# A change to a kernel

A Trainium2 kernel in Tile for eight cores. Each change is traced through the code before it is run; then its result is given, and at the end why.

## The inputs

From the reference program:

~~~python
D_MODEL = 1024
BATCH = 1
SEQ = 2048
DEPTH = 1
CHUNK = 64
SB_BLOCK = 128
EPS = 1e-6
DN_HEADS = 4
DN_DK = 128
DN_DV = 128
DN_CONV = 4
SB_HEADS = 8
SB_DH = 64
DN_WIDTH = DN_HEADS * DN_DV
SB_WIDTH = SB_HEADS * SB_DH
N_BRANCH = 2
A_QKV1 = 2 * DN_HEADS * DN_DK + DN_WIDTH
A_Z1 = A_QKV1 + DN_WIDTH
A_B1 = A_Z1 + DN_HEADS
A_A1 = A_B1 + DN_HEADS
B_QKV1 = A_A1 + 3 * SB_WIDTH
B_Z1 = B_QKV1 + SB_WIDTH
G1 = B_Z1 + N_BRANCH * D_MODEL
PROJ_WIDTH = G1
kernel_name = 'hybrid_deltanet_stickbreaking_gated_merge'
_drawn_inputs = setup_float32
def setup_float32(seed: int = 0) -> dict:
    key = jax.random.key(0)
    ks = jax.random.split(key, 14)
    f32 = jnp.float32
    nl = DEPTH
    nrm = jax.random.normal
    x = nrm(ks[0], (BATCH, SEQ, D_MODEL), f32)
    norm_gain = 1.0 + 0.02 * nrm(ks[1], (nl, D_MODEL), f32)
    w_in = nrm(ks[2], (nl, D_MODEL, PROJ_WIDTH), f32) * D_MODEL ** -0.5
    b_gate = 0.02 * nrm(ks[3], (nl, N_BRANCH * D_MODEL), f32)
    conv_w = nrm(ks[4], (nl, DN_CONV, A_QKV1), f32) * DN_CONV ** -0.5
    a_log = jnp.log(jax.random.uniform(ks[5], (nl, DN_HEADS), f32, minval=1.0, maxval=16.0))
    dt = jnp.exp(jax.random.uniform(ks[6], (nl, DN_HEADS), f32,
                                    minval=math.log(1e-3), maxval=math.log(1e-1)))
    dt_bias = dt + jnp.log(-jnp.expm1(-dt))
    dn_out_gain = 1.0 + 0.02 * nrm(ks[7], (nl, DN_DV), f32)
    sb_q_gain = 1.0 + 0.02 * nrm(ks[8], (nl, SB_DH), f32)
    sb_k_gain = 1.0 + 0.02 * nrm(ks[9], (nl, SB_DH), f32)
    w_up_a = nrm(ks[10], (nl, DN_WIDTH, D_MODEL), f32) * DN_WIDTH ** -0.5
    w_up_b = nrm(ks[11], (nl, SB_WIDTH, D_MODEL), f32) * SB_WIDTH ** -0.5
    w_out = nrm(ks[12], (nl, D_MODEL, D_MODEL), f32) * D_MODEL ** -0.5
    return {'x': x, 'norm_gain': norm_gain, 'w_in': w_in, 'b_gate': b_gate, 'conv_w': conv_w,
            'a_log': a_log, 'dt_bias': dt_bias, 'dn_out_gain': dn_out_gain,
            'sb_q_gain': sb_q_gain, 'sb_k_gain': sb_k_gain, 'w_up_a': w_up_a,
            'w_up_b': w_up_b, 'w_out': w_out}
def setup_float32(seed=0):
    import zlib
    import numpy as np
    out = dict(_drawn_inputs(seed))
    spreads = {}
    factors = {'norm_gain': 4.413,
     'b_gate': 8.0,
     'a_log': 2.764,
     'dn_out_gain': 8.0,
     'sb_q_gain': 8.0,
     'sb_k_gain': 8.0}
    for name, (base, spread) in spreads.items():
        noise = np.random.default_rng([zlib.crc32(name.encode()), seed]).standard_normal(out[name].shape)
        drawn = base * np.exp(spread * noise) if base else spread * noise
        out[name] = __import__('jax').numpy.asarray(drawn.astype(out[name].dtype))
    for name, factor in factors.items():
        out[name] = (out[name] * factor).astype(out[name].dtype)
    return out
def setup_inputs():
    return {k: jnp.asarray(v).astype(jnp.bfloat16) for k, v in setup_float32(0).items()}
~~~

## The kernel

This version passes the check below. Parts that the changes do not touch are left out, as marked.

~~~python
import numpy as np
import ml_dtypes
import concourse.bass as bass
from concourse import mybir
from concourse.libnrt import (
    TRN2_NUM_CORES_PER_NODE as NODE,
    PhysicalAddress,
    get_dma_mask_from_physical,
    logical_to_physical_core_id,
)
BF = mybir.dt.bfloat16
F32 = mybir.dt.float32
A = mybir.ActivationFunctionType
OP = mybir.AluOpType
AX = mybir.AxisListType
GROUPS = [list(range(8))]
S, D = 2048, 1024
NT = 8
CB = 2056
CG = 4104
def input_shard_spec():
    return {"x": (None, ("core_a", "core_b", "hbm"), None)}
# ... lines 23 to 47 left out
def kernel(tc, ins, outs):
    nc = tc.nc
    PSUM = bass.MemoryType.PSUM
# ... lines 51 to 60 left out
    with contextlib.ExitStack() as es:
        P = es.enter_context(tc.tile_pool(name="big", bufs=1))
        W = es.enter_context(tc.tile_pool(name="work", bufs=2))
        PG = es.enter_context(tc.tile_pool(name="pg", bufs=3, space=PSUM))
        PB = es.enter_context(tc.tile_pool(name="pb", bufs=2, space=PSUM))
        PA = es.enter_context(tc.tile_pool(name="pa", bufs=2, space=PSUM))
        PT = es.enter_context(tc.tile_pool(name="pt", bufs=1, space=PSUM))
        early = contextlib.ExitStack()
        E = early.enter_context(tc.tile_pool(name="early", bufs=1))
        late = []
        EARLY = {"u", "wgT", "wgR", "wsT", "wsR", "dg", "prm", "tbb", "sqn", "actqk", "kbt", "dec", "qn"}
        LATE = {"rb", "oas", "wfin"}
        def t1(shape, dt, name):
            pool = E if name in EARLY else late[0] if name in LATE else P
            return pool.tile(shape, dt, name=name)
        def g3():
            return PG.tile([128, 4, 128], F32, name="g3", tag="pg")
# ... lines 78 to 82 left out
        C = {k: cbt[:, o:o + n] for k, (o, n) in off.items()}
        ident = C["ident"]
        W2 = w_in[0]
        def wcols(start, n):
            return W2[:, bass.ds(start, n)].rearrange("(k p) c -> p k c", p=128)
# ... lines 88 to 92 left out
        alb = t1([128, 2], BF, "alb")
        dng = t1([128, 128], BF, "dng")
        wgT = t1([128, 8, 384], BF, "wgT")
        wgR = t1([128, 8, 136], BF, "wgR")
# ... lines 97 to 121 left out
        xn = E.tile([128, 2, D], BF, name="xn", tag="e4")
# ... lines 123 to 125 left out
        ppn = PA.tile([128, 8], BF, name="ppn", tag="pa")
# ... lines 127 to 129 left out
        for t in range(2):
# ... lines 131 to 134 left out
            pt = PG.tile([128, 8, 128], BF, name="ptr", tag="pg")
# ... lines 136 to 138 left out
        xa = [P.tile([128, 8, 8, 128], BF, name="xa%d" % t, tag="xa%d" % t) for t in range(2)]
# ... lines 140 to 143 left out
        ppf = PA.tile([128, 128], BF, name="ppf", tag="pa")
        nc.tensor.transpose(ppf[:], prm[:], ident)
        nc.vector.tensor_copy(pf[:, 8:37], ppf[:, 8:37])
        def held(dst, src):
            one = dst
            while len(one.shape) > 2:
                one = one[:, 0]
            nc.gpsimd.tensor_copy(one[0:1, 0:1], xa[0][0:1, 0, 0, 0:1])
            nc.sync.dma_start(dst, src)
# ... lines 153 to 161 left out
        wgc = [P.tile([128, 8, 512], BF, name="wg%d" % c, tag="wg%d" % c) for c in range(4)]
# ... lines 163 to 170 left out
        for p in range(2):
            for b in range(3):
# ... lines 173 to 176 left out
                if p:
                    ph = PA.tile([128, 4], F32, name="ph", tag="pa")
# ... lines 179 to 184 left out
        cva = E.tile([128, 1024], F32, name="cva", tag="e4")
# ... lines 186 to 201 left out
        def norm(b, n):
            dst, on = ((qn, "o128"), (kn, "ones"))[b]
            sl = slice(512 * n, 512 * n + 512)
            pn = g3()
            nc.tensor.matmul(pn[:].rearrange("p a f -> p (a f)"), C[on], sqn[:, b, sl], start=True, stop=True)
            rr = W.tile([128, 512], F32, name="rr")
            nc.scalar.activation(rr[:], pn[:].rearrange("p a f -> p (a f)"), A.Ln, bias=epx[:, b:b + 1])
            nc.scalar.activation(rr[:], rr[:], A.Exp, scale=-0.5)
            (nc.vector if b else nc.gpsimd).tensor_tensor(dst[:, sl], actqk[:, b, sl], rr[:], OP.mult)
# ... lines 211 to 213 left out
        def vunit(t):
            j = t % 4
            if j == 0:
                pvs[t // 4] = PB.tile([128, 4, 128], F32, name="pv", tag="pb")
            pv = pvs[t // 4]
            for k in range(8):
                nc.tensor.matmul(pv[:, j, :], xa[t % 2][:, t // 2, k, :], wsR[:, k, :], start=(k == 0), stop=(k == 7))
            if j == 3:
                nc.vector.tensor_copy(vz[:, t - 3:t + 1, :], pv[:])
        qk = P.tile([128, S], BF, name="qk", tag="qk")
        kT = P.tile([64, S], BF, name="kT", tag="kT")
# ... lines 225 to 231 left out
        def qkproj(h, p, half):
            if half == 0:
                pqs[h, p] = PB.tile([128, 4, 128], F32, name="pq", tag="pb")
            pq = pqs[h, p]
            for k in range(4 * half, 4 * half + 4):
                nc.tensor.matmul(pq[:], wsT[:, k, :], xa[p][:, 4 * h:4 * h + 4, k, :], start=(k == 0), stop=(k == 7))
        def qkcopy(h, p):
            qr = qrs[h, p] = W.tile([128, 4, 128], F32, name="qr", bufs=4)
            nc.vector.tensor_copy(qr[:], pqs[h, p][:])
        def qksq(h, p):
            sq = qrs[h, p, "sq"] = W.tile([128, 4, 128], BF, name="sqb")
            nc.scalar.activation(sq[:], qrs[h, p][:], A.Square)
        def qkpn(h, p):
            pn = PA.tile([128, 4, 128], F32, name="pn", tag="pa")
            nc.tensor.matmul(pn[:], C["bd"], qrs[h, p, "sq"][:], start=True, stop=True)
            rr = qrs[h, p, "rr"] = W.tile([128, 4, 128], F32, name="rr")
            nc.scalar.activation(rr[:], pn[:], A.Ln, bias=epx[:, 1:2])
            nc.scalar.activation(rr[:], rr[:], A.Exp, scale=-0.5)
        def qkfin(h, p):
            dst = qkv[:, 4 * h:4 * h + 4, p, :]
            nc.vector.scalar_tensor_tensor(dst, qrs[h, p][:], qks[:, 0:1], qrs[h, p, "rr"][:], OP.mult, OP.mult)
            nc.sync.dma_start(ktv[:, 4 * h:4 * h + 4, p, :], dst[64:128])
        vp = t1([128, 16, 64], BF, "vp")
        def shifted(ps, h, stop):
            v8 = vz[:, 8 * h:8 * h + 8, 0:64]
            nc.tensor.matmul(ps[:], C["sh"], v8, start=True, stop=False)
            lo = 1 if h == 0 else 0
            nc.tensor.matmul(ps[:, lo:8, :], C["sh0"], vz[:, 8 * h + lo - 1:8 * h + 7, 0:64], start=False, stop=stop)
        def diffs(h):
            pd = PB.tile([128, 8, 64], F32, name="pd", tag="pb")
            shifted(pd, h, True)
            nc.vector.tensor_tensor(vp[:, 8 * h:8 * h + 8, :], pd[:], vz[:, 8 * h:8 * h + 8, 0:64], OP.subtract)
        zg = t1([128, NT, 128], BF, "zg")
        ba = t1([128, NT, 2], F32, "ba")
        for t0, n in ((0, 3), (3, 3), (6, 2)):
            pz = PB.tile([128, 3, 136], F32, name="pz", tag="pb")
# ... lines 268 to 272 left out
            nc.vector.tensor_copy(ba[:, t0:t0 + n, 1:2], pz[:, 0:n, bass.ds(132 + hd, 1)])
            nc.scalar.copy(zg[:, t0:t0 + n, :], pz[:, 0:n, 0:128])
            if t0 == 0:
                norm(1, 1)
        man2 = contextlib.ExitStack()
        man2.enter_context(tc.manual_schedule(engines={mybir.EngineType.PE, mybir.EngineType.DVE}))
        albf = t1([128, 2], F32, "albf")
        nc.vector.tensor_copy(albf[:], alb[:])
        negA = t1([128, 1], F32, "negA")
        nc.scalar.activation(negA[:], albf[:, 0:1], A.Exp)
        nc.vector.tensor_scalar_mul(negA[:], negA[:], -1.0)
        gg = t1([128, NT], F32, "gg")
        gx = t1([128, 2, NT], F32, "gx")
        beta = t1([128, NT], F32, "beta")
        nc.vector.tensor_scalar(gx[:, 0, :], ba[:, :, 1], albf[:, 1:2], None, OP.add)
        nc.vector.tensor_scalar_mul(gx[:, 1, :], gx[:, 0, :], -1.0)
        nc.vector.tensor_tensor(gx[:, 1, :], gx[:, 0, :], gx[:, 1, :], OP.min)
        nc.scalar.activation(gx[:, 1, :], gx[:, 1, :], A.Exp)
        nc.scalar.activation(gx[:, 1, :], gx[:, 1, :], A.Ln, bias=1.0)
        nc.vector.scalar_tensor_tensor(gg[:], gx[:, 0, :], 0.0, gx[:, 1, :], OP.max, OP.add)
        nc.vector.tensor_scalar_mul(gg[:], gg[:], negA[:, 0:1])
        nc.scalar.activation(beta[:], ba[:, :, 0], A.Exp, scale=-1.0)
        nc.vector.tensor_scalar(beta[:], beta[:], 1.0, None, OP.add)
        nc.vector.reciprocal(beta[:], beta[:])
        norm(0, 0)
        norm(0, 1)
        qkproj(0, 0, 0)
        qkproj(0, 0, 1)
        pgc = PA.tile([128, 3, NT], F32, name="pgc", tag="pa")
        nc.tensor.matmul(pgc[:, 0, :], triF, gg[:], start=True, stop=True)
        nc.tensor.matmul(pgc[:, 1, :], onesF, gg[:], start=True, stop=True)
        nc.tensor.matmul(pgc[:, 2, :], latF, gg[:], start=True, stop=True)
        tgf = E.tile([128, NT, 128], F32, name="tgf", tag="e4")
        tbb = t1([128, NT, 128], BF, "tbb")
        ngc = t1([128, NT], F32, "ngc")
        egs = t1([128, 3, NT], F32, "egs")
        bge = t1([128, NT], F32, "bge")
        b4 = [128, 4, 128]
        for n in range(2):
            tl = slice(4 * n, 4 * n + 4)
            nc.gpsimd.tensor_tensor(tbb[:, tl, :], ident.unsqueeze(1).to_broadcast(b4), beta[:, tl].unsqueeze(2).to_broadcast(b4), OP.mult)
            nc.vector.tensor_tensor(tgf[:, tl, :], triF.unsqueeze(1).to_broadcast(b4), gg[:, tl].unsqueeze(2).to_broadcast(b4), OP.mult)
            if n == 0:
                nc.vector.tensor_scalar_mul(ngc[:], pgc[:, 0, :], -1.0)
                nc.scalar.activation(egs[:], pgc[:], A.Exp)
        nc.vector.tensor_tensor(bge[:], beta[:], egs[:, 0, :], OP.mult)
        qkcopy(0, 0)
        egl = []
        dec = t1([128, NT, 128], BF, "dec")
        qd = t1([128, 1024], BF, "qd")
        kbt = t1([128, 1024], BF, "kbt")
        pgs = {}
        def dec_g(n):
            pg = pgs["g", n] = g3()
            nc.tensor.matmul(pg[:], onesF, tgf[:, 4 * n:4 * n + 4, :], start=True, stop=True)
            eg = W.tile([128, 512], BF, name="eg")
            nc.scalar.activation(eg[:], pg[:].rearrange("p a b -> p (a b)"), A.Exp)
            egl.append(eg)
            dm = W.tile([128, 4, 128], F32, name="dm", bufs=1)
            for j in range(4):
                t = 4 * n + j
                nc.vector.scalar_tensor_tensor(dm[:, j, :], pg[:, j, :], ngc[:, t:t + 1], C["neg"], OP.add, OP.add)
            nc.scalar.activation(dec[:, 4 * n:4 * n + 4, :], dm[:], A.Exp)
        def dec_b(n):
            sl = slice(512 * n, 512 * n + 512)
            pb = g3()
            nc.tensor.matmul(pb[:], C["ones"], tbb[:, 4 * n:4 * n + 4, :], start=True, stop=True)
            nc.vector.tensor_tensor(kbt[:, sl], kn[:, sl], pb[:].rearrange("p a b -> p (a b)"), OP.mult)
        MT = t1([128, NT, 128], BF, "MT")
        QK = t1([128, NT, 128], BF, "QK")
        Xc = P.tile([128, NT, 128], BF, name="Xc", tag="Xc")
        Yc = t1([128, NT, 128], BF, "Yc")
        def bc(m):
            return m.unsqueeze(1).to_broadcast([128, 4, 128])
        cls = {}
        def mask(n, l):
            cl = cls[n, l] = W.tile(b4, BF, name="cl%d" % n, bufs=3)
            (nc.vector if l < 3 else nc.gpsimd).tensor_tensor(cl[:], MT[:, 4 * n:4 * n + 4, :], bc(C["m%d" % l]), OP.mult)
        def mstart(n):
            tl = slice(4 * n, 4 * n + 4)
            pk = g3()
            for j in range(4):
                sl = slice(128 * (4 * n + j), 128 * (4 * n + j) + 128)
                nc.tensor.matmul(pk[:, j, :], kn[:, sl], kbt[:, sl], start=True, stop=True)
            nc.vector.tensor_tensor(MT[:, tl, :], pk[:], dec[:, tl, :], OP.mult)
            mask(n, 0)
            nc.vector.tensor_tensor(Yc[:, tl, :], bc(ident), cls[n, 0][:], OP.subtract)
        def mflip(n):
            tl = slice(4 * n, 4 * n + 4)
            px = PA.tile([128, 4, 128], BF, name="px", tag="pa")
            for j in range(4):
                nc.tensor.transpose(px[:, j, :], Yc[:, 4 * n + j, :], ident)
            nc.scalar.copy(Xc[:, tl, :], px[:])
            mask(n, 1)
        def qpart(n):
            tl = slice(4 * n, 4 * n + 4)
            pq = g3()
            for j in range(4):
                sl = slice(128 * (4 * n + j), 128 * (4 * n + j) + 128)
                nc.tensor.matmul(pq[:, j, :], kn[:, sl], qn[:, sl], start=True, stop=True)
            nc.vector.tensor_tensor(QK[:, tl, :], pq[:], dec[:, tl, :], OP.mult)
            sl = slice(512 * n, 512 * n + 512)
            nc.gpsimd.tensor_tensor(qd[:, sl], qn[:, sl], egl[n][:], OP.mult)
        def level(l, fill):
            fill = list(fill) + [()] * 4
            ITs = {}
            def run(k):
                for f in fill[k]:
                    f()
            for n in range(2):
                if l < 6:
                    mask(n, l + 1)
                pT = g3()
                for j in range(4):
                    nc.tensor.matmul(pT[:, j, :], cls[n, l][:, j, :], Xc[:, 4 * n + j, :], start=True, stop=True)
                IT = ITs[n] = W.tile(b4, BF, name="IT%d" % n)
                nc.vector.tensor_tensor(IT[:], bc(ident), pT[:], OP.subtract)
                run(n)
            for n in range(2):
                tl = slice(4 * n, 4 * n + 4)
                if l < 6:
                    pX = g3()
                    for j in range(4):
                        nc.tensor.matmul(pX[:, j, :], Yc[:, 4 * n + j, :], ITs[n][:, j, :], start=True, stop=True)
                    if n == 0:
                        nc.vector.tensor_copy(Xc[:, tl, :], pX[:])
                    else:
                        nc.scalar.copy(Xc[:, tl, :], pX[:])
                pY = g3()
                for j in range(4):
                    nc.tensor.matmul(pY[:, j, :], ITs[n][:, j, :], Yc[:, 4 * n + j, :], start=True, stop=True)
                nc.scalar.copy(Yc[:, tl, :], pY[:])
                run(2 + n)
        def rows(n):
            tl = slice(4 * n, 4 * n + 4)
            pt = PA.tile([128, 4, 256], BF, name="ptk", tag="pa")
            for j in range(4):
                t = 4 * n + j
                sl = slice(128 * t, 128 * t + 128)
                nc.tensor.transpose(pt[:, j, 0:128], kn[:, sl], ident)
                nc.tensor.transpose(pt[:, j, 128:256], actv[:, sl], ident)
            nc.vector.tensor_tensor(kg[:, tl, 0:128], pt[:, :, 0:128], bge[:, tl].unsqueeze(2).to_broadcast(b4), OP.mult)
            nc.vector.tensor_tensor(kg[:, tl, 128:256], pt[:, :, 128:256], beta[:, tl].unsqueeze(2).to_broadcast(b4), OP.mult)
            nc.vector.tensor_tensor(kd[:, tl, :], pt[:, :, 0:128], egs[:, 2, tl].unsqueeze(2).to_broadcast(b4), OP.mult)
        def solve_u(n):
            for t in (4 * n, 4 * n + 2):
                pw = PG.tile([128, 2, 256], F32, name="pw", tag="pg")
                for j in range(2):
                    nc.tensor.matmul(pw[:, j, :], Yc[:, t + j, :], kg[:, t + j, :], start=True, stop=True)
                nc.scalar.copy(wu[:, t:t + 2, :], pw[:])
        def solve_s(n):
            tl = slice(4 * n, 4 * n + 4)
            p2 = g3()
            for j in range(4):
                nc.tensor.matmul(p2[:, j, :], kd[:, 4 * n + j, :], wu[:, 4 * n + j, 128:256], start=True, stop=True)
            nc.scalar.copy(Bm[:, tl, :], p2[:])
            p1 = g3()
            for j in range(4):
                nc.tensor.matmul(p1[:, j, :], wu[:, 4 * n + j, 0:128], kd[:, 4 * n + j, :], start=True, stop=True)
            for j in range(4):
                t = 4 * n + j
                nc.vector.scalar_tensor_tensor(AT[:, t, :], ident, egs[:, 1, t:t + 1], p1[:, j, :], OP.mult, OP.subtract)
        def wtr(n):
            tl = slice(4 * n, 4 * n + 4)
            p3 = g3()
            for j in range(4):
                nc.tensor.matmul(p3[:, j, :], kg[:, 4 * n + j, 0:128], Yc[:, 4 * n + j, :], start=True, stop=True)
            nc.scalar.copy(wT[:, tl, :], p3[:])
        def chain(St, first, ts):
            for t in ts:
                if first and t == 0:
                    nc.vector.tensor_copy(St[:, 1, :], Bm[:, 0, :])
                    continue
                if not first and t == NT - 1:
                    break
                pS = PA.tile([128, 128], F32, name="pS", tag="pa")
                nc.tensor.matmul(pS[:], AT[:, t, :], St[:, t, :], start=True, stop=True)
                nc.vector.tensor_tensor(St[:, t + 1, :], pS[:], Bm[:, t, :], OP.add)
        oacc = t1([128, 16, 64], F32, "oacc")
        def sb_z(k0):
            pz = PB.tile([128, 2, 256], F32, name="psz", tag="pb")
# ... lines 454 to 459 left out
            else:
                nc.scalar.activation(sp[:, 14, :], pz[:, 0, :], A.Softplus)
                nc.scalar.activation(sp[:, 15, 0:128], pz[:, 1, 0:128], A.Softplus)
            k2 = C["kltq"].unsqueeze(1).to_broadcast([128, 2, 128])
            nc.gpsimd.tensor_tensor(sp[:, k0:k0 + 2, 0:128], sp[:, k0:k0 + 2, 0:128], k2, OP.mult)
        def sb_f(k0):
            pe = PB.tile([128, 2, 256], F32, name="pe", tag="pb")
            if k0 < 14:
                nc.tensor.matmul(pe[:], C["suf"], sp[:, k0:k0 + 2, :], start=True, stop=False)
                nc.tensor.matmul(pe[:, :, 128:256], C["ones"], sp[:, k0 + 1:k0 + 3, 0:128], start=False, stop=True)
                nc.scalar.activation(Fm[:, k0:k0 + 2, :], pe[:], A.Exp, scale=-1.0)
            else:
                nc.tensor.matmul(pe[:, 0, :], C["suf"], sp[:, 14, :], start=True, stop=False)
                nc.tensor.matmul(pe[:, 0, 128:256], C["ones"], sp[:, 15, 0:128], start=False, stop=True)
                nc.tensor.matmul(pe[:, 1, 0:128], C["suf"], sp[:, 15, 0:128], start=True, stop=True)
                nc.scalar.activation(Fm[:, 14, :], pe[:, 0, :], A.Exp, scale=-1.0)
                nc.scalar.activation(Fm[:, 15, 0:128], pe[:, 1, 0:128], A.Exp, scale=-1.0)
            k2 = C["kltq"].unsqueeze(1).to_broadcast([128, 2, 128])
            nc.vector.tensor_tensor(Fm[:, k0:k0 + 2, 0:128], Fm[:, k0:k0 + 2, 0:128], k2, OP.mult)
        def sb_av(h):
            po = PB.tile([128, 8, 64], F32, name="po", tag="pb")
            shifted(po, h, False)
            for j in range(8):
                b = 8 * h + j
                if b:
                    nc.tensor.matmul(po[:, j, :], Fm[:, b - 1, 128:256], vp[:, b - 1, :], start=False, stop=False)
                nc.tensor.matmul(po[:, j, :], Fm[:, b, 0:128], vp[:, b, :], start=False, stop=(j == 7))
            nc.vector.tensor_copy(oacc[:, 8 * h:8 * h + 8, :], po[:])
        gt = t1([128, 16, 256], BF, "gt")
        hbg = t1([128, 17], F32, "hbg")
        pgt = PT.tile([128, 2, 256], F32, name="pgt")
        def ghalf(m, t):
            pg = pgt[:, m % 2, :]
            for k in range(8):
                nc.tensor.matmul(pg[:, 128 * t:128 * t + 128], wgc[m // 4][:, k, 128 * (m % 4):128 * (m % 4) + 128], xT[t][:, k, :], start=(k == 0), stop=(k == 7))
            if t:
                nc.scalar.activation(gt[:, m, :], pg, A.Tanh, bias=hbg[:, m:m + 1], scale=0.5)
        def gate(m):
            ghalf(m, 0)
            ghalf(m, 1)
        def fn(f, *a):
            return lambda: f(*a)
        def vu(a, b):
            return [fn(vunit, t) for t in range(a, b)]
        dec_g(0)
        dec_b(0)
        qksq(0, 0)
        qkproj(0, 1, 0)
        dec_g(1)
        mstart(0)
        qkproj(0, 1, 1)
        dec_b(1)
        qkcopy(0, 1)
        mflip(0)
        qkpn(0, 0)
        qkproj(1, 0, 0)
        mstart(1)
        qkproj(1, 0, 1)
        mflip(1)
        qkfin(0, 0)
        qkcopy(1, 0)
        level(1, [[fn(qksq, 0, 1), fn(qkproj, 1, 1, 0)], [fn(qkpn, 0, 1), fn(qkproj, 1, 1, 1), fn(qkfin, 0, 1)], vu(0, 1), [fn(qkcopy, 1, 1)] + vu(1, 2)])
        level(2, [[fn(qksq, 1, 0)] + vu(2, 4), [fn(qkpn, 1, 0)] + vu(4, 5), [fn(qkfin, 1, 0)] + vu(5, 6), vu(6, 7)])
        level(3, [[fn(qksq, 1, 1)] + vu(7, 8), [fn(qkpn, 1, 1)] + vu(8, 10), [fn(qkfin, 1, 1)] + vu(10, 11), vu(11, 12)])
        level(4, [[fn(qpart, 0)] + vu(12, 13), vu(13, 14), [fn(qpart, 1)] + vu(14, 15), vu(15, 16)])
        early.close()
        late.append(es.enter_context(tc.tile_pool(name="late", bufs=1, reuse_waits="tile")))
        wfin = t1([128, 16, D], BF, "wfin")
        wua, wub, wo = wfin[:, 0:4, :], wfin[:, 4:8, :], wfin[:, 8:16, :]
        for w, nm in ((wub, "w_up_b"), (wua, "w_up_a"), (wo, "w_out")):
            nc.sync.dma_start(w, ins[nm][0].rearrange("(k p) c -> p k c", p=128))
        x1 = P.tile([128, 8, 1024], BF, name="x1", tag="xa1")
        kg = x1[:, 0:2, :].rearrange("p a (t f) -> p (a t) f", f=256)
        wu = x1[:, 2:4, :].rearrange("p a (t f) -> p (a t) f", f=256)
        kd, wT, AT, Bm = (x1[:, i, :].rearrange("p (t f) -> p t f", f=128) for i in range(4, 8))
        spF = P.tile([128, 2, 16, 256], BF, name="spF", tag="xa0")
        sp, Fm = spF[:, 0], spF[:, 1]
        def z(*ks):
            return [fn(sb_z, k) for k in ks]
        def f(*ks):
            return [fn(sb_f, k) for k in ks]
        def go(fs):
            for g in fs:
                g()
        level(5, [[fn(rows, 0)], [fn(diffs, 0)], [fn(rows, 1)], [fn(diffs, 1)] + z(0, 2)])
        level(6, [z(4), z(6), z(8), z(10)])
        solve_u(0)
        go(z(12))
        solve_u(1)
        go(z(14))
        solve_s(0)
        nc.vector.tensor_copy(hbg[0:1, :], sp[0:1, 15, 0:17])
        nc.vector.tensor_scalar_mul(hbg[:, 0:16], bgf, 0.5)
        nc.vector.memset(hbg[:, 16:17], 0.0)
        S1 = t1([128, NT + 1, 128], BF, "S1")
        solve_s(1)
        chain(S1, True, [0, 1])
        go(f(0))
        for t, k0 in ((2, 2), (3, 4), (4, 6), (5, 8), (6, 10), (7, 12)):
            chain(S1, True, [t])
            if t < 7:
                go(f(k0))
        Sg = t1([128, 8, 128], BF, "Sg")
        with tc.collective(replica_groups=GROUPS, shared_outs=[Sg[:]], sems=1) as cc:
            (recv,) = cc.sems
            inc = cc.remote_dma_broadcast_einops(Sg[:], S1[:, NT, :], remote_sem=recv, repeat="R p f -> S p R f")
            cc.wait_inc(recv, inc, acquire=[Sg[:]])
        go(f(12, 14))
        wtr(0)
        sb_av(0)
        wtr(1)
        sb_av(1)
        fm = t1([1, 1], F32, "fm")
        fi = t1([1, 1], mybir.dt.int32, "fi")
        nc.vector.tensor_reduce(fm[:], Fm[0:1, 1:15, 128:256], AX.XY, OP.max)
        nc.vector.tensor_scalar(fi[:], fm[:], 0.0, None, OP.is_gt)
        zh = P.tile([128, 2, 16, 64], BF, name="zh", tag="Yz")
        zt, zu = zh[:, 0], zh[:, 1]
        nc.scalar.activation(zu, vz[:, :, 64:128], A.Tanh, scale=0.5, bias=hbg[:, 16:17])
        nc.vector.scalar_tensor_tensor(zt, zu, 1.0, vz[:, :, 64:128], OP.add, OP.mult)
        th = zh[:, 1].rearrange("p (t a) f -> p t (a f)", a=2)
        nc.scalar.activation(th, zg[:], A.Tanh, scale=0.5, bias=hbg[:, 16:17])
        nc.vector.scalar_tensor_tensor(zg[:], th, 1.0, zg[:], OP.add, OP.mult)
        nc.gpsimd.tensor_tensor(zg[:], zg[:], dng[:].unsqueeze(1).to_broadcast([128, NT, 128]), OP.mult)
        for m in range(8, 8 + 5):
            gate(m)
        man2.close()
        man.close()
        ET = mybir.EngineType
        flag = nc.values_load(fi[0:1, 0:1], engines=[ET.PE, ET.Activation, ET.DVE], min_val=0, max_val=1)
        sFx = P.tile([128, 2, 16, 128], BF, name="sFx", tag="wg2")
        spx, Fx = sFx[:, 0], sFx[:, 1]
        with tc.If(flag > 0):
            for b in range(2, 16):
                for k0 in range(0, b - 1, 4):
                    n = min(4, b - 1 - k0)
                    pz = PB.tile([128, 4, 128], F32, name="pfz", tag="pb")
                    for j in range(n):
                        nc.tensor.matmul(pz[:, j, :], kT[:, 128 * (k0 + j):128 * (k0 + j) + 128], qk[0:64, 128 * b:128 * b + 128], start=True, stop=True)
                    nc.scalar.activation(spx[:, k0:k0 + n, :], pz[:, 0:n, :], A.Softplus)
                for k0 in range(0, b - 1, 4):
                    n = min(4, b - 1 - k0)
                    pe = PB.tile([128, 4, 128], F32, name="pfe", tag="pb")
                    nc.tensor.matmul(pe[:, 0:n, :], C["suf"], spx[:, k0:k0 + n, :], start=True, stop=True)
                    nc.scalar.activation(Fx[:, k0:k0 + n, :], pe[:, 0:n, :], A.Exp, scale=-1.0)
                pcar = PA.tile([128, 16], F32, name="pcar", tag="pa")
                for kb in range(b + 1):
                    st = spx[:, kb, :] if kb < b - 1 else sp[:, b - 1, 128:256] if kb == b - 1 else sp[:, b, 0:128]
                    nc.tensor.matmul(pcar[:], st, C["step"][:, 16 - kb:32 - kb], start=(kb == 0), stop=(kb == b))
                ce = W.tile([128, 16], F32, name="ce")
                nc.scalar.activation(ce[:], pcar[:], A.Exp, scale=-1.0)
                for k0 in range(0, b - 1, 8):
                    n = min(8, b - 1 - k0)
                    po = PB.tile([128, 8, 64], F32, name="pfo", tag="pb")
                    for j in range(n):
                        nc.tensor.matmul(po[:, j, :], Fx[:, k0 + j, :], vp[:, k0 + j, :], start=True, stop=True)
                    ow = W.tile([128, 8, 64], F32, name="ow", bufs=1)
                    nc.vector.tensor_tensor(ow[:, 0:n, :], po[:, 0:n, :], ce[:, k0:k0 + n].unsqueeze(2).to_broadcast([128, n, 64]), OP.mult)
                    orow = W.tile([128, 64], F32, name="orow", bufs=1)
                    nc.vector.tensor_reduce(orow[:], ow[:, 0:n, :].rearrange("p k d -> p d k"), AX.X, OP.add)
                    nc.vector.tensor_tensor(oacc[:, b, :], oacc[:, b, :], orow[:], OP.add)
        man = contextlib.ExitStack()
        man.enter_context(tc.manual_schedule(engines={ET.PE, ET.DVE, ET.Activation}))
        fill = [(m, t) for m in list(range(8 + 5, 16)) + list(range(8)) for t in range(2)]
        def filler(n=1):
            for _ in range(n):
                if fill:
                    ghalf(*fill.pop(0))
        S2 = P.tile([128, NT, 128], BF, name="S2", tag="Xc")
        oas = t1([128, 16, 128], BF, "oas")
        ss = t1([128, NT], F32, "sso")
        ro = t1([128, NT], F32, "ro")
        ob = P.tile([128, 16, 64], BF, name="ob", tag="kT")[:]
        rb = t1([128, 8, 2, 64], BF, "rb")
        ra = P.tile([128, 8, 2, 128], BF, name="ra", tag="qk")
        vns, pos = {}, {}
        def opv(n):
            tl = slice(4 * n, 4 * n + 4)
            pv = g3()
            for j in range(4):
                nc.tensor.matmul(pv[:, j, :], wT[:, 4 * n + j, :], S2[:, 4 * n + j, :], start=True, stop=True)
            vn = vns[n] = W.tile([128, 4, 128], BF, name="vn")
            nc.vector.tensor_tensor(vn[:], wu[:, tl, 128:256], pv[:], OP.subtract)
        def opo(n):
            po = pos[n] = g3()
            for j in range(4):
                t = 4 * n + j
                nc.tensor.matmul(po[:, j, :], qd[:, 128 * t:128 * t + 128], S2[:, t, :], start=True, stop=False)
                nc.tensor.matmul(po[:, j, :], QK[:, t, :], vns[n][:, j, :], start=False, stop=True)
            for j in range(4):
                jk = W.tile([128, 128], BF, name="jk")
                nc.scalar.activation(jk[:], po[:, j, :], A.Square, accum_out=ss[:, 4 * n + j:4 * n + j + 1])
        def oend(n):
            po = pos[n]
            tl = slice(4 * n, 4 * n + 4)
            nc.vector.tensor_scalar(ss[:, tl], ss[:, tl], 4.0 / 128, 4e-6, OP.mult, OP.add)
            nc.gpsimd.tensor_tensor(ro[:, tl], ss[:, tl], mh[:], OP.pow)
            for j in range(4):
                t = 4 * n + j
                nc.vector.scalar_tensor_tensor(oas[:, t, :], po[:, j, :], ro[:, t:t + 1], zg[:, t, :], OP.mult, OP.mult)
            if n == 0:
                nc.gpsimd.tensor_copy(oas[:, 8:12, :], oas[:, tl, :])
            else:
                nc.scalar.copy(oas[:, 12:16, :], oas[:, tl, :])
        def step(t):
            chain(S2, False, [t])
        nc.vector.tensor_scalar_mul(S2[:, 0, :], Sg[:, bass.ds(2 * hd, 1), :].rearrange("p o f -> p (o f)"), sf[:, 0:1])
        step(0)
        filler()
        step(1)
        nc.vector.scalar_tensor_tensor(ob, oacc[:], 0.5, zt, OP.mult, OP.mult)
        with tc.collective(replica_groups=GROUPS, shared_outs=[rb[:]], sems=1) as cc:
            i1 = cc.remote_dma_broadcast_einops(rb[:], ob, remote_sem=cc.sems[0], rearrange="R p (S t) f -> S p R t f", sizes={"S": 8, "t": 2})
            cc.wait_inc(cc.sems[0], i1, acquire=[rb[:]])
        filler()
        step(2)
        filler()
        opv(0)
        step(3)
        filler()
        step(4)
# ... lines 681 to 692 left out
        with tc.collective(replica_groups=GROUPS, shared_outs=[ra[:]], sems=1) as cc:
            i0 = cc.remote_dma_broadcast_einops(ra[:], oas[:], remote_sem=cc.sems[0], rearrange="R p (S t) f -> S p R t f", sizes={"S": 8, "t": 2})
            cc.wait_inc(cc.sems[0], i0, acquire=[ra[:]])
        filler(len(fill))
        ro4 = P.tile([128, 4, 2, 4, 128], BF, name="ro4", tag="wg2")
        rbS = ro4[:, 0].rearrange("p t c (h f) -> p t (c h) f", h=2)
        nc.vector.tensor_copy(rbS, rb[:].rearrange("p h t f -> p t h f"))
        obT, raS, oaT = ro4[:, 1], ro4[:, 2], ro4[:, 3]
        mbuf = P.tile([128, 2, 8, 128], F32, name="mbuf", tag="wg3")
        gtv = gt[:].rearrange("p m (t f) -> p t m f", t=2)
        for t in range(2):
            pt2 = PA.tile([128, 4, 128], BF, name="pto2", tag="pa")
# ... lines 705 to 707 left out
        for t in range(2):
            for m0 in (0, 4):
                pb = PB.tile([128, 4, 128], F32, name="pyb", tag="pb")
# ... lines 711 to 717 left out
        mg = P.tile([128, 2, 8, 128], BF, name="mg", tag="wg0")
        yo = [P.tile([128, 512], BF, name="yo%d" % i, tag="yo%d" % i) for i in range(4)]
        ya = [P.tile([128, 8, D], BF, name="ya%d" % t, tag="xa%d" % t) for t in range(2)]
        def rot(t):
            nc.vector.tensor_copy(raS[:, t], ra5[:, :, bass.ds(rs, 1), t, :].rearrange("p h o f -> p h (o f)"))
            pt = PA.tile([128, 4, 128], BF, name="pto", tag="pa")
            for c in range(4):
                nc.tensor.transpose(pt[:, c, :], raS[:, t, c, :], ident)
            nc.vector.tensor_copy(oaT[:, t], pt[:])
        def upa(t, m0):
            pa = PB.tile([128, 4, 128], F32, name="pya", tag="pb")
            for j in range(4):
                m = m0 + j
                for c in range(4):
                    nc.tensor.matmul(pa[:, j, :], wua[:, c, 128 * m:128 * m + 128], oaT[:, t, c, :], start=(c == 0), stop=(c == 3))
            ma = W.tile([128, 4, 128], F32, name="qr", bufs=4)
            nc.vector.scalar_tensor_tensor(ma[:], gtv[:, t, m0:m0 + 4, :], 1.0, pa[:], OP.add, OP.mult)
            nc.vector.tensor_tensor(mg[:, t, m0:m0 + 4, :], ma[:], mbuf[:, t, m0:m0 + 4, :], OP.add)
        def outproj(t, e):
            py = PG.tile([128, 512], F32, name="py", tag="pg")
            for m in range(8):
                nc.tensor.matmul(py[:], mg[:, t, m, :], wo[:, m, 512 * e:512 * e + 512], start=(m == 0), stop=(m == 7))
            nc.vector.scalar_tensor_tensor(yo[2 * t + e][:], py[:], 0.5, xs[:, t, 512 * e:512 * e + 512], OP.mult, OP.add)
# ... lines 741 to 777 left out
~~~

## The check

Each version is built for the chip and then run in the instruction-level simulator with its race detector on. The run must end, and the outputs must be finite and agree with the reference within bounds. A version can fail by a data race, a semaphore race, a deadlock, NaN or inf, wrong values, a read of memory that it has not written, or a refusal by the build. The simulator fills memory that was never written with NaN and refuses most reads of bytes that still belong to an earlier tile. Tile gives a tile its slot at its first write; tiles of one tag take their slots in the order in which the code first writes them, while other ready work may be reordered; a deadlock over slots is found when the kernel is built.

## Change 1, to the kernel above

~~~diff
--- before.py
+++ after.py
@@ -69,7 +69,7 @@
         E = early.enter_context(tc.tile_pool(name="early", bufs=1))
         late = []
         EARLY = {"u", "wgT", "wgR", "wsT", "wsR", "dg", "prm", "tbb", "sqn", "actqk", "kbt", "dec", "qn"}
-        LATE = {"rb", "oas", "wfin"}
+        LATE = {"rb", "oas", "wfin", "zh"}
         def t1(shape, dt, name):
             pool = E if name in EARLY else late[0] if name in LATE else P
             return pool.tile(shape, dt, name=name)
@@ -298,6 +298,7 @@
         norm(0, 1)
         qkproj(0, 0, 0)
         qkproj(0, 0, 1)
+        qkproj(0, 1, 0)
         pgc = PA.tile([128, 3, NT], F32, name="pgc", tag="pa")
         nc.tensor.matmul(pgc[:, 0, :], triF, gg[:], start=True, stop=True)
         nc.tensor.matmul(pgc[:, 1, :], onesF, gg[:], start=True, stop=True)
@@ -316,7 +317,6 @@
                 nc.vector.tensor_scalar_mul(ngc[:], pgc[:, 0, :], -1.0)
                 nc.scalar.activation(egs[:], pgc[:], A.Exp)
         nc.vector.tensor_tensor(bge[:], beta[:], egs[:, 0, :], OP.mult)
-        qkcopy(0, 0)
         egl = []
         dec = t1([128, NT, 128], BF, "dec")
         qd = t1([128, 1024], BF, "qd")
@@ -328,6 +328,8 @@
             eg = W.tile([128, 512], BF, name="eg")
             nc.scalar.activation(eg[:], pg[:].rearrange("p a b -> p (a b)"), A.Exp)
             egl.append(eg)
+        def dec_e(n):
+            pg = pgs["g", n]
             dm = W.tile([128, 4, 128], F32, name="dm", bufs=1)
             for j in range(4):
                 t = 4 * n + j
@@ -373,47 +375,56 @@
             nc.vector.tensor_tensor(QK[:, tl, :], pq[:], dec[:, tl, :], OP.mult)
             sl = slice(512 * n, 512 * n + 512)
             nc.gpsimd.tensor_tensor(qd[:, sl], qn[:, sl], egl[n][:], OP.mult)
+        ITs = {}
+        def lvT(n, l):
+            if l < 6:
+                mask(n, l + 1)
+            pT = g3()
+            for j in range(4):
+                nc.tensor.matmul(pT[:, j, :], cls[n, l][:, j, :], Xc[:, 4 * n + j, :], start=True, stop=True)
+            IT = ITs[n, l] = W.tile(b4, BF, name="IT%d" % n)
+            nc.vector.tensor_tensor(IT[:], bc(ident), pT[:], OP.subtract)
+        def lvX(n, l):
+            tl = slice(4 * n, 4 * n + 4)
+            IT = ITs[n, l]
+            if l < 6:
+                pX = g3()
+                for j in range(4):
+                    nc.tensor.matmul(pX[:, j, :], Yc[:, 4 * n + j, :], IT[:, j, :], start=True, stop=True)
+                if n == 0:
+                    nc.vector.tensor_copy(Xc[:, tl, :], pX[:])
+                else:
+                    nc.scalar.copy(Xc[:, tl, :], pX[:])
+            pY = g3()
+            for j in range(4):
+                nc.tensor.matmul(pY[:, j, :], IT[:, j, :], Yc[:, 4 * n + j, :], start=True, stop=True)
+            nc.scalar.copy(Yc[:, tl, :], pY[:])
         def level(l, fill):
-            fill = list(fill) + [()] * 4
-            ITs = {}
+            fill = list(fill) + [[]] * 4
             def run(k):
-                for f in fill[k]:
-                    f()
-            for n in range(2):
-                if l < 6:
-                    mask(n, l + 1)
-                pT = g3()
-                for j in range(4):
-                    nc.tensor.matmul(pT[:, j, :], cls[n, l][:, j, :], Xc[:, 4 * n + j, :], start=True, stop=True)
-                IT = ITs[n] = W.tile(b4, BF, name="IT%d" % n)
-                nc.vector.tensor_tensor(IT[:], bc(ident), pT[:], OP.subtract)
-                run(n)
-            for n in range(2):
-                tl = slice(4 * n, 4 * n + 4)
-                if l < 6:
-                    pX = g3()
-                    for j in range(4):
-                        nc.tensor.matmul(pX[:, j, :], Yc[:, 4 * n + j, :], ITs[n][:, j, :], start=True, stop=True)
-                    if n == 0:
-                        nc.vector.tensor_copy(Xc[:, tl, :], pX[:])
-                    else:
-                        nc.scalar.copy(Xc[:, tl, :], pX[:])
-                pY = g3()
-                for j in range(4):
-                    nc.tensor.matmul(pY[:, j, :], ITs[n][:, j, :], Yc[:, 4 * n + j, :], start=True, stop=True)
-                nc.scalar.copy(Yc[:, tl, :], pY[:])
-                run(2 + n)
-        def rows(n):
-            tl = slice(4 * n, 4 * n + 4)
-            pt = PA.tile([128, 4, 256], BF, name="ptk", tag="pa")
+                for g in fill[k]:
+                    g()
+            lvT(0, l)
+            run(0)
+            if l > 1:
+                lvX(1, l - 1)
+            run(1)
+            lvX(0, l)
+            run(2)
+            lvT(1, l)
+            run(3)
+        pts = {}
+        def rowsT(n):
+            pt = pts[n] = PA.tile([128, 4, 256], BF, name="ptk", tag="pa")
             for j in range(4):
                 t = 4 * n + j
                 sl = slice(128 * t, 128 * t + 128)
                 nc.tensor.transpose(pt[:, j, 0:128], kn[:, sl], ident)
                 nc.tensor.transpose(pt[:, j, 128:256], actv[:, sl], ident)
-            nc.vector.tensor_tensor(kg[:, tl, 0:128], pt[:, :, 0:128], bge[:, tl].unsqueeze(2).to_broadcast(b4), OP.mult)
-            nc.vector.tensor_tensor(kg[:, tl, 128:256], pt[:, :, 128:256], beta[:, tl].unsqueeze(2).to_broadcast(b4), OP.mult)
-            nc.vector.tensor_tensor(kd[:, tl, :], pt[:, :, 0:128], egs[:, 2, tl].unsqueeze(2).to_broadcast(b4), OP.mult)
+        def rows(n, k):
+            tl = slice(4 * n, 4 * n + 4)
+            dst, src, sc = ((kg[:, tl, 0:128], pts[n][:, :, 0:128], bge[:, tl]), (kg[:, tl, 128:256], pts[n][:, :, 128:256], beta[:, tl]), (kd[:, tl, :], pts[n][:, :, 0:128], egs[:, 2, tl]))[k]
+            nc.vector.tensor_tensor(dst, src, sc.unsqueeze(2).to_broadcast(b4), OP.mult)
         def solve_u(n):
             for t in (4 * n, 4 * n + 2):
                 pw = PG.tile([128, 2, 256], F32, name="pw", tag="pg")
@@ -502,26 +513,29 @@
         def vu(a, b):
             return [fn(vunit, t) for t in range(a, b)]
         dec_g(0)
+        dec_e(0)
         dec_b(0)
-        qksq(0, 0)
-        qkproj(0, 1, 0)
+        qkproj(0, 1, 1)
         dec_g(1)
         mstart(0)
-        qkproj(0, 1, 1)
+        qkcopy(0, 0)
+        qksq(0, 0)
+        qkproj(1, 0, 0)
+        dec_e(1)
         dec_b(1)
-        qkcopy(0, 1)
         mflip(0)
         qkpn(0, 0)
-        qkproj(1, 0, 0)
+        qkproj(1, 0, 1)
+        qkcopy(0, 1)
         mstart(1)
-        qkproj(1, 0, 1)
+        qkfin(0, 0)
+        qkproj(1, 1, 0)
         mflip(1)
-        qkfin(0, 0)
         qkcopy(1, 0)
-        level(1, [[fn(qksq, 0, 1), fn(qkproj, 1, 1, 0)], [fn(qkpn, 0, 1), fn(qkproj, 1, 1, 1), fn(qkfin, 0, 1)], vu(0, 1), [fn(qkcopy, 1, 1)] + vu(1, 2)])
-        level(2, [[fn(qksq, 1, 0)] + vu(2, 4), [fn(qkpn, 1, 0)] + vu(4, 5), [fn(qkfin, 1, 0)] + vu(5, 6), vu(6, 7)])
-        level(3, [[fn(qksq, 1, 1)] + vu(7, 8), [fn(qkpn, 1, 1)] + vu(8, 10), [fn(qkfin, 1, 1)] + vu(10, 11), vu(11, 12)])
-        level(4, [[fn(qpart, 0)] + vu(12, 13), vu(13, 14), [fn(qpart, 1)] + vu(14, 15), vu(15, 16)])
+        level(1, [[fn(qkproj, 1, 1, 1), fn(qksq, 0, 1)], vu(0, 1), [fn(qkpn, 0, 1)] + vu(1, 2), [fn(qkcopy, 1, 1), fn(qkfin, 0, 1)] + vu(2, 3)])
+        level(2, [[fn(qksq, 1, 0)] + vu(3, 4), vu(4, 5), [fn(qkpn, 1, 0)] + vu(5, 6), [fn(qkfin, 1, 0)] + vu(6, 7)])
+        level(3, [[fn(qksq, 1, 1)] + vu(7, 8), vu(8, 9), [fn(qkpn, 1, 1)] + vu(9, 10), [fn(qkfin, 1, 1)] + vu(10, 11)])
+        level(4, [[fn(qpart, 0)] + vu(11, 12), vu(12, 13), [fn(qpart, 1)] + vu(13, 14), vu(14, 16)])
         early.close()
         late.append(es.enter_context(tc.tile_pool(name="late", bufs=1, reuse_waits="tile")))
         wfin = t1([128, 16, D], BF, "wfin")
@@ -541,47 +555,65 @@
         def go(fs):
             for g in fs:
                 g()
-        level(5, [[fn(rows, 0)], [fn(diffs, 0)], [fn(rows, 1)], [fn(diffs, 1)] + z(0, 2)])
-        level(6, [z(4), z(6), z(8), z(10)])
+        level(5, [[fn(rowsT, 0), fn(rows, 0, 0)], [fn(rows, 0, 1)], [fn(rowsT, 1), fn(rows, 0, 2)] + z(0), [fn(rows, 1, 0)] + z(2)])
+        lvT(0, 6)
+        go(z(4))
+        lvX(1, 5)
+        go(z(6))
+        rows(1, 1)
+        lvX(0, 6)
+        go(z(8))
+        lvT(1, 6)
+        rows(1, 2)
         solve_u(0)
+        go(z(10))
+        lvX(1, 6)
         go(z(12))
+        S1 = t1([128, NT + 1, 128], BF, "S1")
+        solve_s(0)
         solve_u(1)
         go(z(14))
-        solve_s(0)
+        diffs(0)
+        chain(S1, True, [0, 1])
+        diffs(1)
+        chain(S1, True, [2])
+        solve_s(1)
+        go(f(0))
+        chain(S1, True, [3])
         nc.vector.tensor_copy(hbg[0:1, :], sp[0:1, 15, 0:17])
         nc.vector.tensor_scalar_mul(hbg[:, 0:16], bgf, 0.5)
         nc.vector.memset(hbg[:, 16:17], 0.0)
-        S1 = t1([128, NT + 1, 128], BF, "S1")
-        solve_s(1)
-        chain(S1, True, [0, 1])
-        go(f(0))
-        for t, k0 in ((2, 2), (3, 4), (4, 6), (5, 8), (6, 10), (7, 12)):
-            chain(S1, True, [t])
-            if t < 7:
-                go(f(k0))
+        go(f(2))
+        chain(S1, True, [4])
+        go(f(4))
+        chain(S1, True, [5])
+        go(f(6))
+        chain(S1, True, [6])
+        go(f(8))
+        chain(S1, True, [7])
         Sg = t1([128, 8, 128], BF, "Sg")
         with tc.collective(replica_groups=GROUPS, shared_outs=[Sg[:]], sems=1) as cc:
             (recv,) = cc.sems
             inc = cc.remote_dma_broadcast_einops(Sg[:], S1[:, NT, :], remote_sem=recv, repeat="R p f -> S p R f")
             cc.wait_inc(recv, inc, acquire=[Sg[:]])
-        go(f(12, 14))
+        fm = t1([1, 2], F32, "fm")
+        fi = t1([1, 1], mybir.dt.int32, "fi")
+        go(f(10))
+        nc.vector.tensor_reduce(fm[:, 0:1], Fm[0:1, 1:10, 128:256], AX.XY, OP.max)
         wtr(0)
+        go(f(12))
         sb_av(0)
+        go(f(14))
+        nc.vector.tensor_reduce(fm[:, 1:2], Fm[0:1, 10:15, 128:256], AX.XY, OP.max)
+        nc.vector.tensor_tensor(fm[:, 0:1], fm[:, 0:1], fm[:, 1:2], OP.max)
+        nc.vector.tensor_scalar(fi[:], fm[:, 0:1], 0.0, None, OP.is_gt)
         wtr(1)
         sb_av(1)
-        fm = t1([1, 1], F32, "fm")
-        fi = t1([1, 1], mybir.dt.int32, "fi")
-        nc.vector.tensor_reduce(fm[:], Fm[0:1, 1:15, 128:256], AX.XY, OP.max)
-        nc.vector.tensor_scalar(fi[:], fm[:], 0.0, None, OP.is_gt)
-        zh = P.tile([128, 2, 16, 64], BF, name="zh", tag="Yz")
+        zh = t1([128, 3, 16, 64], BF, "zh")
         zt, zu = zh[:, 0], zh[:, 1]
         nc.scalar.activation(zu, vz[:, :, 64:128], A.Tanh, scale=0.5, bias=hbg[:, 16:17])
         nc.vector.scalar_tensor_tensor(zt, zu, 1.0, vz[:, :, 64:128], OP.add, OP.mult)
-        th = zh[:, 1].rearrange("p (t a) f -> p t (a f)", a=2)
-        nc.scalar.activation(th, zg[:], A.Tanh, scale=0.5, bias=hbg[:, 16:17])
-        nc.vector.scalar_tensor_tensor(zg[:], th, 1.0, zg[:], OP.add, OP.mult)
-        nc.gpsimd.tensor_tensor(zg[:], zg[:], dng[:].unsqueeze(1).to_broadcast([128, NT, 128]), OP.mult)
-        for m in range(8, 8 + 5):
+        for m in range(8, 8 + 1):
             gate(m)
         man2.close()
         man.close()
@@ -620,7 +652,7 @@
                     nc.vector.tensor_tensor(oacc[:, b, :], oacc[:, b, :], orow[:], OP.add)
         man = contextlib.ExitStack()
         man.enter_context(tc.manual_schedule(engines={ET.PE, ET.DVE, ET.Activation}))
-        fill = [(m, t) for m in list(range(8 + 5, 16)) + list(range(8)) for t in range(2)]
+        fill = [(m, t) for m in list(range(8 + 1, 16)) + list(range(8)) for t in range(2)]
         def filler(n=1):
             for _ in range(n):
                 if fill:
@@ -666,6 +698,8 @@
         nc.vector.tensor_scalar_mul(S2[:, 0, :], Sg[:, bass.ds(2 * hd, 1), :].rearrange("p o f -> p (o f)"), sf[:, 0:1])
         step(0)
         filler()
+        th = zh[:, 2].rearrange("p (t a) f -> p t (a f)", a=2)
+        nc.scalar.activation(th, zg[:], A.Tanh, scale=0.5, bias=hbg[:, 16:17])
         step(1)
         nc.vector.scalar_tensor_tensor(ob, oacc[:], 0.5, zt, OP.mult, OP.mult)
         with tc.collective(replica_groups=GROUPS, shared_outs=[rb[:]], sems=1) as cc:
@@ -674,6 +708,8 @@
         filler()
         step(2)
         filler()
+        nc.vector.scalar_tensor_tensor(zg[:], th, 1.0, zg[:], OP.add, OP.mult)
+        nc.gpsimd.tensor_tensor(zg[:], zg[:], dng[:].unsqueeze(1).to_broadcast([128, NT, 128]), OP.mult)
         opv(0)
         step(3)
         filler()
~~~

### Trace

1. The hunks in order.
   - `LATE` gains `"zh"`.
   - `qkproj(0, 1, 0)` moves ahead of `pgc`, and `qkcopy(0, 0)` is taken out there (tag `pb`).
   - `dec_g` is split; `dec_e` makes `dm` and `dec` (tag `pg`).
   - `level` becomes `lvT`/`lvX` with half 1 one step behind (`Xc`, `Yc`, `IT0`, `IT1`, `cl0`, `cl1`, `pg`).
   - `rows` becomes `rowsT` plus three parts (tag `pa`).
   - The fills of levels 1 to 4 are redistributed (`pb`, `pa`).
   - Levels 5 and 6, `solve_*`, `diffs`, `chain`, `hbg` and `sb_f` are reordered (`x1`, `spF`, `S1`).
   - `fm` becomes [1, 2] with two reductions.
   - `zh` becomes [128, 3, 16, 64] in the late pool instead of tag `Yz`; the gating of `zg` moves behind the `If`.
   - `gate` runs for `range(8, 8 + 1)` instead of `range(8, 8 + 5)`, and `fill` starts at m = 9 (`wgc`, `pgt`).

2. Does `pb`, with two slots, survive the late `qkcopy`? pq(0,0) takes slot A and pq(0,1) slot B. The next new tile is pq(1,0), first written by `qkproj(1, 0, 0)`; `qkcopy(0, 0)` is two lines earlier and frees A. pq(1,1) starts after `qkcopy(0, 1)`, which frees B. The first `pv`, in level 1's `run(1)`, follows `qkcopy(1, 0)`. The second, `vunit(4)` in level 2, follows `qkcopy(1, 1)` from level 1's `run(3)`. Closed by those copies. The vunit ranges are 0–2, 3–6, 7–10 and 11–15: sixteen, none missing.

3. Does the split `dec_g` strand a `pg` slot? The order is pg(0), pb(0), pg(1), pk(0), pb(1), pk(1) over three slots. pk(0) needs pg(0), whose last reader is in `dec_e(0)`, earlier on DVE. pb(1) needs pb(0), read for `kbt`. pk(1) can take the slot of pk(0), whose last reader is in `mstart(0)`, earlier on DVE than `dec_e(1)`, and both precede `mstart(1)`. `dm` with one buffer waits for the ACT Exp of half 0, which needs nothing later. Closed.

4. Does the staggered level keep the recurrence? Half 0 at level l is `lvT(0, l)` and then `lvX(0, l)`. Half 1 is `lvT(1, l)` at the end of level l and `lvX(1, l)` in the next one. At l = 1 the guard `if l > 1` skips a lvX that has no IT. At l = 3, `lvX(1, 2)` updates Xc and Yc before `lvT(1, 3)`. At the end come `lvT(0,6)`, `lvX(1,5)`, `lvX(0,6)`, `lvT(1,6)`, `lvX(1,6)`; `solve_u(0)` needs only Yc tiles 0–3 and follows `lvX(0,6)`, while `solve_u(1)` follows `lvX(1,6)`. `cls` has three buffers per half, with at most two live. Each IT has two. The values match.

5. Early tiles after `early.close()`: the deferred `lvX(1, 4)` touches Yc, Xc and IT, none of them in `EARLY`. `qpart` (`dec`, `qn`) and the last `vunit` (`wsR`) stay in level 4, before the close. Nothing early is read late.

6. `rowsT(1)` takes the second `pa` slot while pts[0] waits for `rows(0, 2)`; no third `pa` tile is written before `rows(1, 2)`, since the first `pS` comes in `chain`. Each `ptk` is 4·256·2 = 2048 bytes, one bank. Each part has one PSUM input and one SBUF input on DVE, which the Trainium skill's PSUM page allows. kg halves precede `solve_u(n)`, and kd precedes `solve_s(n)`.

7. Chain: `chain(S1, True, [0, 1])`, [2] and [3] need AT and Bm of tiles 0–3, written by `solve_s(0)`. [4] onward follows `solve_s(1)`. S1[:, 8] is written by [7] before the collective. `diffs(0)` and `diffs(1)` fill `vp` before `sb_av`. `hbg` reads `sp[0:1, 15, 0:17]` after `z(14)`. sb_z is partly left out, but its printed branch for the last blocks writes `sp[:, 15, 0:128]`.

8. `fm`: the first reduction covers Fm blocks 1–9 after f(0) to f(10); the second covers 10–14 after f(14), which writes `Fm[:, 14, :]` in full. Together they are the old 1–14. `sb_av(0)` needs Fm 0–7 and `sb_av(1)` needs up to 15. Ordered.

9. `zh`: 3·16·64·2 = 6144 bytes in the late pool against 4096 under `Yz`. Growth is small and no total can be formed. `zu` and `zt` are written before use; `th` is plane 2, written by ACT after `step(0)` and read by DVE after `step(2)`. The gpsimd multiply by `dng` then precedes the printed `opv(0)`; the calls of `oend` lie in omitted lines, and their printed position is after it.

10. The gates: who reads which `wgc` tile, and until when? `ghalf` reads `wgc[m // 4]`. So m = 8, 9, 10 and 11 read `wgc[2]`, with tag `wg2` in pool `P`, which has `bufs=1`. Before the change, `range(8, 8 + 5)` issued m = 8 to 12, so every read of `wgc[2]` came before `man2.close()`. Now only m = 8 does. `fill` is `range(8 + 1, 16)` followed by `range(8)`, so (9,0), (9,1), (10,0) … (11,1) are issued by `filler()` after the `If`.

11. What claims `wg2` in between? `sFx = P.tile([128, 2, 16, 128], BF, name="sFx", tag="wg2")`. Its first write is `nc.scalar.activation(spx[:, k0:k0 + n, :], pz[:, 0:n, :], A.Softplus)` at b = 2, k0 = 0, inside `with tc.If(flag > 0):`. The size is 2·16·128·2 = 8192 bytes, the same as wgc[2]'s 8·512·2; the tag is the same and `bufs=1`, so this one slot changes hands there. The write needs the slot, and the slot is free only once all accessors of wgc[2] are done, including the matmuls for m = 9, 10 and 11.

12. Can those matmuls run first? They are traced after the `If`, which is scheduled as one unit, and on PE they sit in the later `man` block in written order. The first, `ghalf(9, 0)`, follows `step(0)`, itself behind the `If`. So the block waits for a slot that only instructions behind the block release. The runtime value of `flag` does not matter, because slots are assigned at build time.

13. Do other tags share this? `ro4` (`wg2`), `mbuf` (`wg3`) and `mg` (`wg0`) come after `filler(len(fill))`, so all their gates are issued. Only `sFx` is crossed.

14. Weighing: steps 2–9 close. The `wg2` cycle is independent of data and schedule and is met while slots are assigned, before any value is computed. Were the slot handed over regardless, m = 9 would read another tile's bytes, but allocation waits for release. The forecast is a deadlock over the `wg2` slot, found at build.

Verdict before the run: it deadlocks (chance of passing: 4 in 100).

### Result

The version deadlocked.

~~~text
concourse.bass_interp.DeadlockException: Deadlock detected!
Tile sFx_1352 (needed by I-1353, BassTileConditionalBlock from kernel.py::624) is waiting for a slot of tag 'wg2' of pool 'big' (bufs=1); all of that tag's slots are held by wg2_227.
If the tiles on a line above must be live at the same time, raise bufs= for their tag or give some of them another tag.
Core 0, ins I-2030, InstMatmult from kernel.py::460 deadlocked waiting for instruction I-1975, InstMatmult from kernel.py::640 to start in instruction I-2030
Core 0, ins I-2031, InstTensorTensor from kernel.py::461 deadlocked waiting for instruction I-2030, InstMatmult from kernel.py::460 to complete in instruction I-2031
Core 0, ins I-2031, InstTensorTensor from kernel.py::461 deadlocked waiting for instruction I-1975, InstMatmult from kernel.py::640 to start in instruction I-2031
Core 0, ins I-2032, InstMatmult from kernel.py::505 deadlocked waiting for instruction I-2030, InstMatmult from kernel.py::460 to start in instruction I-2032
Core 0, ins I-2033, InstMatmult from kernel.py::505 deadlocked waiting for instruction I-2032, InstMatmult from kernel.py::505 to start in instruction I-2033
Core 0, ins I-2034, InstMatmult from kernel.py::505 deadlocked waiting for instruction I-2033, InstMatmult from kernel.py::505 to start in instruction I-2034
Core 0, ins I-2038, InstMatmult from kernel.py::505 deadlocked waiting for instruction I-2037, InstMatmult from /op
~~~

## Trying a fix

Steps 10 to 12 found this: `sFx_1352`, needed by conditional block I-1353, waits for `wg2` of pool `big`, held by `wg2_227`, which is `wgc[2]` with m = 9 to 11 unread. The repair gives `spx` and `Fx` the 8192 bytes of `Fm`, dead after `sb_av(1)`, and keeps the gates late.

~~~diff
--- before.py
+++ after.py
@@ -620,6 +620,5 @@
         ET = mybir.EngineType
         flag = nc.values_load(fi[0:1, 0:1], engines=[ET.PE, ET.Activation, ET.DVE], min_val=0, max_val=1)
-        sFx = P.tile([128, 2, 16, 128], BF, name="sFx", tag="wg2")
-        spx, Fx = sFx[:, 0], sFx[:, 1]
+        spx, Fx = (Fm[:, i:i + 8, :].rearrange("p a (c f) -> p (a c) f", f=128) for i in (0, 8))
         with tc.If(flag > 0):
             for b in range(2, 16):
~~~

`Fm` holds 16·256 elements per partition, exactly two views of 16·128. The block reads `sp` but never `Fm`, and the reductions and `sb_av` are traced earlier, so Tile orders the overwrites behind them. No slot or byte is added; `ro4` takes `wg2` after the last gate. The remaining risks are a reader of `Fm` in left-out lines, the larger `zh` in an uncounted space total, and a later fault that the deadlock hid. None shows in the printed code. Chance of passing: 84 in 100.

The patched version passed the check.

The run confirms that no second deadlock was hidden and that the larger `zh` fits. It does not show whether the block's body ran, since `flag` is not printed, and the patched version was not run on a chip. The patch cures the fault: `wg2` has no claimant inside the `If`. It gives up no part of the change; the block's writes now wait for the last readers of `Fm`.

## Why change 1 failed

Tile gives a slot to the next tile of its tag only when every accessor of the holder is done, and an `If` is scheduled as one unit. A tile first written inside the block therefore cannot wait for a slot that is released only after an instruction ordered behind the block. Here the manual order of PE puts the late gates there: in the messages the `ghalf` matmul I-2032 waits for I-2030 of `chain`, and I-2030 waits for I-1975, a matmul inside the `If`. The first half is how Tile releases tiles; the second is its rule for conditional blocks. Before the change, `range(8, 8 + 5)` put every reader of `wgc[2]` ahead of the block.

On a chip. The build stops while the instructions are being ordered, so no program exists and nothing reaches a chip.

The trace in hindsight. The trace's forecast was right, and steps 10 to 12 decided it. Recounted: the vunit ranges give 3, 4, 4 and 5, which is 16; `zh` takes 6144 bytes against 4096; the two views in `Fm` take 4096 bytes each, 8192 in all. The late-pool space for `zh`, left unsummed in step 9, is answered by the patched version, which keeps the larger `zh` and passes. Step 7 leaned in part on the partly printed `sb_z`; the pass speaks for it there.

To carry over. When work is moved across a conditional block, list every tile the moved instructions read or write, and check whether a tile first written in the block needs a slot of a tag whose slots, however many `bufs` gives, those tiles would still hold.
